# A change to a kernel

A Trainium2 kernel in Tile for eight cores. Each change is traced through the code before it is run; then its result is given, and at the end why.

## The inputs

From the reference program:

~~~python
D_MODEL = 1024
BATCH = 1
SEQ = 256
DEPTH = 2
FOX_HEADS = 8
FOX_HEAD_DIM = 64
FOX_WIDTH = FOX_HEADS * FOX_HEAD_DIM
Q_BLOCK = 128
CONV_CHANNELS = D_MODEL // 2
CONV_WIDTH = 31
MLSTM_HEADS = 8
MLSTM_HEAD_DIM = 128
MLSTM_WIDTH = MLSTM_HEADS * MLSTM_HEAD_DIM
MLSTM_CONV_WIDTH = 4
MLSTM_CHUNK = 64
D_FF = 2816
N_EXPERTS = 8
TOP_K = 2
D_FF_EXPERT = 3584
EPS = 1e-6
IN0_WIDTH = 3 * FOX_WIDTH + FOX_HEADS + 2 * CONV_CHANNELS
IN1_WIDTH = 3 * MLSTM_WIDTH + 2 * MLSTM_HEADS
kernel_name = "fox_conformer_mlstm_moe_hybrid"
_drawn_inputs = setup_float32
def setup_float32(seed: int = 0) -> dict:
    key = jax.random.key(0)
    ks = iter(jax.random.split(key, 32))
    def nrm(shape, scale):
        return jax.random.normal(next(ks), shape, jnp.float32) * scale
    def gain(n):
        return 1.0 + nrm((n,), 0.02)
    D = D_MODEL
    return {
        "x": nrm((BATCH, SEQ, D), 1.0),
        "l0_norm1_g": gain(D),
        "l0_w_in": nrm((D, IN0_WIDTH), D ** -0.5),
        "l0_b_f": 2.0 + nrm((FOX_HEADS,), 0.5),
        "l0_dw_w": nrm((CONV_WIDTH, CONV_CHANNELS), CONV_WIDTH ** -0.5),
        "l0_dw_b": nrm((CONV_CHANNELS,), 0.02),
        "l0_cln_g": gain(CONV_CHANNELS),
        "l0_cln_b": nrm((CONV_CHANNELS,), 0.02),
        "l0_w_out": nrm((FOX_WIDTH + CONV_CHANNELS, D), (FOX_WIDTH + CONV_CHANNELS) ** -0.5),
        "l0_norm2_g": gain(D),
        "l0_w_gate": nrm((D, D_FF), D ** -0.5),
        "l0_w_up": nrm((D, D_FF), D ** -0.5),
        "l0_w_down": nrm((D_FF, D), D_FF ** -0.5),
        "l1_norm1_g": gain(D),
        "l1_w_in": nrm((D, IN1_WIDTH), D ** -0.5),
        "l1_b_i": nrm((MLSTM_HEADS,), 0.1),
        "l1_b_f": 3.0 + nrm((MLSTM_HEADS,), 0.5),
        "l1_conv_w": nrm((MLSTM_CONV_WIDTH, MLSTM_WIDTH), MLSTM_CONV_WIDTH ** -0.5),
        "l1_conv_b": nrm((MLSTM_WIDTH,), 0.02),
        "l1_wq_head": nrm((MLSTM_HEADS, MLSTM_HEAD_DIM, MLSTM_HEAD_DIM), MLSTM_HEAD_DIM ** -0.5),
        "l1_wk_head": nrm((MLSTM_HEADS, MLSTM_HEAD_DIM, MLSTM_HEAD_DIM), MLSTM_HEAD_DIM ** -0.5),
        "l1_hnorm_g": gain(MLSTM_WIDTH),
        "l1_w_out": nrm((MLSTM_WIDTH, D), MLSTM_WIDTH ** -0.5),
        "l1_norm2_g": gain(D),
        "l1_router": nrm((D, N_EXPERTS), D ** -0.5),
        "l1_e_gate": nrm((N_EXPERTS, D, D_FF_EXPERT), D ** -0.5),
        "l1_e_up": nrm((N_EXPERTS, D, D_FF_EXPERT), D ** -0.5),
        "l1_e_down": nrm((N_EXPERTS, D_FF_EXPERT, D), D_FF_EXPERT ** -0.5),
        "final_norm_g": gain(D),
    }
def setup_float32(seed=0):
    import zlib
    import numpy as np
    out = dict(_drawn_inputs(seed))
    spreads = {}
    factors = {'l1_b_i': 64.0,
     'l1_hnorm_g': 2.86,
     'final_norm_g': 7.426,
     'l0_cln_b': 2.674,
     'l1_norm2_g': 6.124}
    for name, (base, spread) in spreads.items():
        noise = np.random.default_rng([zlib.crc32(name.encode()), seed]).standard_normal(out[name].shape)
        drawn = base * np.exp(spread * noise) if base else spread * noise
        out[name] = __import__('jax').numpy.asarray(drawn.astype(out[name].dtype))
    for name, factor in factors.items():
        out[name] = (out[name] * factor).astype(out[name].dtype)
    return out
def setup_inputs():
    return {k: jnp.asarray(v).astype(jnp.bfloat16) for k, v in setup_float32(0).items()}
~~~

## The kernel

This version passes the check below. Parts that the changes do not touch are left out, as marked.

~~~python
import numpy as np
import concourse.bass as bass
import concourse.tile as tile
from concourse import mybir
AF = mybir.ActivationFunctionType
ALU = mybir.AluOpType
AX = mybir.AxisListType
BF, FH, F32, U16 = mybir.dt.bfloat16, mybir.dt.float16, mybir.dt.float32, mybir.dt.uint16
C8 = ("core_a", "core_b", "hbm")
GROUPS = [list(range(8))]
EPS = 1e-6
NEG = -1.0e30
TIERS = (80, 96, 128, 256)
NT = len(TIERS) - 1
def input_shard_spec():
    col, row, vec = (None, C8), (C8, None), (C8,)
    ex = (C8, None, None)
    return {
        "l0_b_f": vec, "l0_dw_w": col, "l0_dw_b": vec, "l0_cln_g": vec, "l0_cln_b": vec,
        "l0_norm2_g": vec, "l1_norm1_g": vec,
        "l0_w_out": col, "l0_w_gate": col, "l0_w_up": col, "l0_w_down": row,
        "l1_b_i": vec, "l1_b_f": vec, "l1_conv_w": col, "l1_conv_b": vec,
        "l1_wq_head": ex, "l1_wk_head": ex, "l1_hnorm_g": vec, "l1_w_out": col,
        "l1_router": row, "l1_e_gate": ex, "l1_e_up": ex, "l1_e_down": ex,
    }
def _consts(nc):
    p = np.arange(128)
    sel4 = np.stack([(p // 16) % 4 == q for q in range(4)])
    return (nc.inline_tensor(np.arange(256, dtype=np.float16)[None], name="iotac"),
            nc.inline_tensor(sel4.astype(np.float16), name="sel4c"),
            nc.inline_tensor(np.eye(8, dtype=np.float32), name="eye8"),
            nc.inline_tensor(((np.arange(16)[:, None] % 2 == 0) == (p[None] >= 64)).astype(np.float32) / 512, name="o512c"))
def kernel(tc, ins, outs):
    nc = tc.nc
    mm = nc.tensor.matmul
    V, S, G = nc.vector, nc.scalar, nc.gpsimd
    SYNC = mybir.DependencyInfo(mybir.DependencyClass.Sync, mybir.DependencyReason.DATA)
    out = outs[0]
    x = ins["x"][0]
    pid = nc.sync.partition_id()
    kiota, ksel4, k8, ko512 = _consts(nc)
    with tc.sbuf_pool(name="sb", bufs=1) as sb, tc.sbuf_pool(name="tmp", bufs=1) as tp, \
            tc.sbuf_pool(name="ew", bufs=7) as ew, tc.psum_pool(name="ps", bufs=4) as pp:
        def T(shape, dt, name, **kw):
            return sb.tile(shape, dt, name=name, **kw)
        def T4(shape, dt, name):
            return sb.tile(shape, dt, name=name, tag="g4k", bufs=5)
        def K1(name):
            return tp.tile([128, 256], F32, name=name, tag="t1k", bufs=8)
        def KH(name):
            return tp.tile([128, 256], FH, name=name, tag="t1h", bufs=6)
        def t_(shape, name, dt=F32):
            return tp.tile(shape, dt, name=name)
        def PS(name, dt=F32, tag="A", bufs=None):
            return pp.tile([128, 512 if dt == F32 else 1024], dt, name=name, tag=tag, bufs=bufs or (4 if tag == "A" else 3))
        def after(i, anchor):
            tc.add_manual_dep(i.ins, anchor.ins.name, SYNC, reason="order")
            return i
        def split(col, name, scale=1.0):
            h = tp.tile([128, 2, col.shape[1]], FH, name=name)
            if scale == 1.0:
                V.tensor_copy(h[:, 0, :], col)
                V.tensor_tensor(h[:, 1, :], col, h[:, 0, :], op=ALU.subtract)
            else:
                V.tensor_scalar(h[:, 0, :], col, scale, None, op0=ALU.mult)
                V.scalar_tensor_tensor(h[:, 1, :], col, scale, h[:, 0, :], op0=ALU.mult, op1=ALU.subtract)
            return h
        def bc(h, part, j):
            return h[:, part, j:j + 1].to_broadcast([128, 128])
        S.preload_act_table_set("natural_log_exp_and_others")
# ... lines 71 to 74 left out
        c16 = T([128, 128], FH, "c16")
        ident = c16[:]
        G.memset(ident, 0.0)
        G.affine_select(out=ident, in_=ident, compare_op=ALU.not_equal, fill=1.0, base=0,
                        pattern=[[-1, 128]], channel_multiplier=1)
# ... lines 80 to 82 left out
        G.affine_select(out=u16, in_=u16, compare_op=ALU.is_ge, fill=0.0, base=0,
                        pattern=[[1, 128]], channel_multiplier=-1)
        zz = T4([128, 512], BF, "zz")
        V.memset(zz[:], 0.0)
        dwr = T([16, 128], BF, "dwr")
        V.memset(dwr[:], 0.0)
        cv = T([128, 14], BF, "cv")
        cf = T([128, 14], F32, "cf")
        V.memset(cv[:], 0.0)
        win0 = ins["l0_w_in"][:, :].rearrange("(k p) c -> p k c", p=128)
        wa = T([128, 8, 4, 64], BF, "wa")
        wv = T([128, 8, 65], BF, "wv")
        for i, off in enumerate((512, 2056, 0, 1544)):
            nc.sync.dma_start(out=wa[:, :, i, :], in_=win0[:, :, bass.ds(pid * 64 + off, 64)])
        nc.sync.dma_start(out=wv[:, :, 0:64], in_=win0[:, :, bass.ds(pid * 64 + 1024, 64)])
        nc.sync.dma_start(out=wv[:, :, 64:65], in_=win0[:, :, bass.ds(pid + 1536, 1)])
        gr = T([16, 128], BF, "gr")
        for i, n in enumerate(("l0_norm1_g", "l1_norm2_g")):
            nc.scalar.dma_start(out=gr[8 * i:8 * i + 8, :], in_=ins[n][:].rearrange("(k p) -> k p", p=128))
        for i in range(2):
            n = 16 - i
            nc.gpsimd.dma_start(out=dwr[0:n, 64 - 64 * i:128 - 64 * i], in_=ins["l0_dw_w"][:, :][i:31:2, :])
        U2 = T([128, 288], FH, "U2")
        G.memset(U2[:], 0.0)
        B0F, DWB, CLG, CLB, BI, BF1, CB1, HNG, G2O, GF, GM = range(11)
        nc.gpsimd.dma_start(out=cv[:, B0F:B0F + 1], in_=ins["l0_b_f"][:].partition_broadcast(128))
        for c, n in ((DWB, "l0_dw_b"), (CLG, "l0_cln_g"), (CLB, "l0_cln_b")):
            for h in range(2):
                nc.gpsimd.dma_start(out=cv[64 * h:64 * h + 64, c:c + 1], in_=ins[n][:].unsqueeze(1))
        cwr = T([4, 128], BF, "cwr")
        iota = T([128, 256], FH, "iota")
        rt = T([128, 8], BF, "rt")
        gf4 = T([4, 256], BF, "gf4")
        sel4 = T([4, 128], FH, "sel4")
        U1 = T([128, 259], FH, "U1")
        G.memset(U1[:, 0:3], 0.0)
        wo0 = T([128, 8, 128], BF, "wo0")
        wg = T([128, 8, 352], BF, "wg")
        wu = T([128, 8, 352], BF, "wu")
        wd = T([128, 3, 1024], BF, "wd")
        w1 = T([128, 8, 386], BF, "w1")
        wif = T([128, 8, 16], BF, "wif")
        wqk = T([128, 2, 128], BF, "wqk")
        wo1 = T([128, 8, 128], BF, "wo1")
        oh = T([128, 8], F32, "oh")
        wor = ins["l0_w_out"][:, :].rearrange("(h r p) c -> h p r c", h=2, p=64)
        win1 = ins["l1_w_in"][:, :].rearrange("(k p) c -> p k c", p=128)
        wgr, wur = (ins[n][:, :].rearrange("(k p) c -> p k c", p=128) for n in ("l0_w_gate", "l0_w_up"))
        bulk = []
        def item(us, dst, src):
            bulk.append((us, dst, src))
        item(0.06, cv[:, GF:GF + 1], ins["l0_norm2_g"][:].unsqueeze(1))
        for h in range(2):
            item(0.73, wo0[64 * h:64 * h + 64, :, :], wor[h])
        smalls = []
        def small(us, dst, src):
            smalls.append((us, dst, src))
        for c, n in ((CB1, "l1_conv_b"), (HNG, "l1_hnorm_g"), (GM, "l1_norm1_g")):
# ... lines 141 to 154 left out
        for m in range(2):
            item(0.8, wd[:, m, :], ins["l0_w_down"][128 * m:128 * m + 128, :])
        item(0.6, wd[0:96, 2, :], ins["l0_w_down"][256:352, :])
        item(1.46, wo1[:], ins["l1_w_out"][:, :].rearrange("(r p) c -> p r c", p=128))
        for i, o in ((1, 0), (0, 130), (2, 258)):
            item(1.46, w1[:, :, o:o + 128], win1[:, :, bass.ds(pid * 128 + 1024 * i, 128)])
        item(0.45, wif[:], win1[:, :, 3072:3088])
        item(0.18, wqk[:, 0, :], ins["l1_wq_head"][0])
        item(0.18, wqk[:, 1, :], ins["l1_wk_head"][0])
        item(0.06, oh[:], k8[bass.ds(pid, 1), :].to_broadcast([128, 8]))
        NCH, FC, NB = 14, 256, 7
        MC = FC // 128
        eg = ins["l1_e_gate"][0].rearrange("(k p) f -> p k f", p=128)
        eu = ins["l1_e_up"][0].rearrange("(k p) f -> p k f", p=128)
        ed = ins["l1_e_down"][0].rearrange("(m p) d -> p m d", p=128)
        chunks = []
        def queue_chunk(c, t=None):
            t = t or [ew.tile([128, 8, FC], BF, name="ewg"), ew.tile([128, 8, FC], BF, name="ewu"),
                 ew.tile([128, MC, 1024], BF, name="ewd")]
            f = slice(c * FC, (c + 1) * FC)
            for d, s in ((t[0], eg[:, :, f]), (t[1], eu[:, :, f])):
                for k in (0, 4):
                    item(0.8, d[:, k:k + 4, :], s[:, k:k + 4, :])
            for m in range(MC):
                item(0.8, t[2][:, m, :], ed[:, c * MC + m, :])
            chunks.append(t)
        for c in range(NB):
            queue_chunk(c)
        def pump(us, anchor=None):
            while bulk and us > 0:
                n, d, s = bulk.pop(0)
                us -= n
                i = nc.sync.dma_start(out=d, in_=s)
                if anchor is not None:
                    after(i, anchor)
        pump(8.0)
        wps = PS("wps", tag="W", bufs=1)
        def warm(n, anchor=None, cols=256):
            for _ in range(n):
                i = mm(wps[:, 0:cols], zz[:, 0:128], zz[:, 0:cols], start=True, stop=True)
                if anchor is not None:
                    after(i, anchor)
        warm(6, cols=512)
        epsc = T([128, 2], F32, "epsc")
        V.memset(epsc[:, 0:1], EPS)
        V.memset(epsc[:, 1:2], 1.0)
        eps, one_c = epsc[:, 0:1], epsc[:, 1:2]
        qs = T([128, 1], F32, "qs")
        V.memset(qs[:], 1.0)
        V.memset(qs[0:64, :], 0.125)
        onesr = T([128, 256], F32, "onesr")
        G.memset(onesr[:], 1.0)
        o512 = T([16, 128], F32, "o512")
        nc.gpsimd.dma_start(out=o512[:], in_=ko512[:, :])
        ysel = T([128, 2], FH, "ysel")
        V.memset(ysel[:], 0.0)
# ... lines 211 to 238 left out
        X3 = bufB[:].bitcast(FH).rearrange("p r (j f) -> p r j f", j=2)
        fin = fint[:]
        shared = [bufA[:], bufB[:], stR[:], st1R[:], st2R[:], fint[:]]
        with tc.collective(replica_groups=GROUPS, shared_outs=shared, sems=11) as cc:
            sems = iter(cc.sems)
            def exchange(dst, src, **kw):
                s = next(sems)
                n = cc.remote_dma_broadcast_einops(dst, src, remote_sem=s, **kw)
                cc.wait_inc(s, n, acquire=[dst])
            def lnexp(dst, ss, n, scale=-0.5):
                S.activation(dst, ss, AF.Ln, bias=eps[0:ss.shape[0]], scale=1.0 / n)
                S.activation(dst, dst, AF.Exp, scale=scale)
# ... lines 251 to 284 left out
            DW = T4([128, 16, 64], FH, "DW")
# ... lines 286 to 315 left out
            y16 = tp.tile([128, 128], FH, name="y16")
            yq = tp.tile([128, 128], BF, name="yq")
            V.tensor_scalar(y16[hi], py[hi, 0:128], cf[hi, DWB:DWB + 1], None, op0=ALU.add)
            V.tensor_scalar(y16[lo], py[hi, 128:256], cf[hi, DWB:DWB + 1], None, op0=ALU.add)
            a_y = S.activation(yq[:], y16[:], AF.Square)
            pst = PS("pst")
            mm(pst[0:2, 0:128], ysel[:], y16[:], start=True, stop=True)
            mm(pst[0:2, 128:256], ysel[:], yq[:], start=True, stop=True)
            st = T([2, 256], F32, "st", tag="row")
            a0 = V.tensor_copy(st[:], pst[0:2, 0:256])
            exchange(stR[:], st[:], repeat="R o f -> S (R o) f")
            pump(5.0, a0)
            pay1 = T([128, 256], FH, "pay1")
            pms = PS("pms", tag="B")
            mm(pms[:, 0:256], o512[:], stR[:], start=True, stop=True)
            HT = lambda n, dt=F32: tp.tile([128, 128], dt, name=n)
            var, dy, yn, sy = HT("var"), HT("dy", FH), HT("yn"), HT("sy")
            S.activation(var[:], pms[:, 0:128], AF.Square)
            V.tensor_tensor(dy[:], y16[:], pms[:, 0:128], op=ALU.subtract)
            V.tensor_tensor(var[:], pms[:, 128:256], var[:], op=ALU.subtract)
            V.tensor_scalar(var[:], var[:], 0.0, None, op0=ALU.max)
            lnexp(var[:], var[:], 1.0)
            V.tensor_tensor(yn[:], dy[:], var[:], op=ALU.mult)
            S.activation(sy[:], yn[:], AF.Exp, bias=cf[:, NLB:NLB + 1], scale=cf[:, NLG:NLG + 1])
            S.activation(sy[:], sy[:], AF.Ln, bias=one_c)
            S.activation(sy[:], sy[:], AF.Exp, scale=-1.0)
# ... lines 342 to 369 left out
            P = T([128, 3, 128], FH, "P")
            PT = T([128, 3, 128], FH, "PT")
# ... lines 372 to 399 left out
            def send_stats(xo, dst, name):
                sq = tp.tile([128, 256], BF, name=name + "q")
                S.activation(sq[:], xo[:], AF.Square)
                pr = PS(name + "p", tag="B")
                mm(pr[0:1, 0:256], ones16[:, 0:1], sq[:], start=True, stop=True)
                row = T([1, 256], F32, name + "w", tag="row")
                a = S.copy(row[:], pr[0:1, 0:256])
                exchange(dst, row[:], repeat="R o f -> S (R o) f")
                return a
            def recv_stats(src, name):
                pr = PS(name + "s", tag="B")
                mm(pr[:, 0:256], o8[:], src, start=True, stop=True)
                r = K1(name + "r")
                lnexp(r[:], pr[:, 0:256], 1024)
                return r
            px1 = PS("px1")
            for r in range(8):
                mm(px1[:, 0:256], wo0[:, r, :], cat[:, r, :], start=r == 0, stop=r == 7)
            pay2 = T([128, 256], FH, "pay2")
            a2 = V.scalar_tensor_tensor(pay2[:], px1[:, 0:256], cf[:, GF:GF + 1], xTg[:], op0=ALU.mult, op1=ALU.add)
            x1o = T([128, 256], F32, "x1o")
            V.tensor_tensor(x1o[:], px1[:, 0:256], xTo[:], op=ALU.add)
            exchange(X1, pay2[:], repeat="R p f -> S p R f")
            warm(14, a2)
            pump(0.8, a2)
            a2 = send_stats(x1o, st1R[:], "n1")
            pump(9.0, a2)
            after(V.tensor_copy(cf[:, BI:GM + 1], cv[:, BI:GM + 1]), a2)
            V.tensor_scalar(cf[:, 11:12], cf[:, CB1:CB1 + 1], -1.0, None, op0=ALU.mult)
            x1g = T([128, 256], F32, "x1g", tag="xTg")
            G.tensor_scalar(x1g[:], x1o[:], cf[:, GM:GM + 1], None, op0=ALU.mult)
            r1 = None
            act = T([128, 3, 256], FH, "act")
            for m in range(3):
                w = 128 if m < 2 else 96
                pg, pu = PS("pg"), PS("pu")
                for k in range(8):
                    mm(pg[0:w, 0:256], wg[:, k, 128 * m:128 * m + w], X1[:, k, :], start=k == 0, stop=k == 7)
                for k in range(8):
                    mm(pu[0:w, 0:256], wu[:, k, 128 * m:128 * m + w], X1[:, k, :], start=k == 0, stop=k == 7)
# ... lines 440 to 478 left out
            Wx = T([128, 8, 144], FH, "Wx")
            after(G.tensor_copy(Wx[:, :, 0:128], wo1[:]), a2)
            pwr3 = pwr[:, 0:64].rearrange("p (r e) -> p r e", r=8)
            V.tensor_copy(Wx[:, :, 128:136], pwr3)
            V.tensor_tensor(Wx[:, :, 136:144], pwr3, Wx[:, :, 128:136], op=ALU.subtract)
            pcw = PS("pcw", tag="B")
            mm(pcw[:, 0:4], cwr[:], ident[0:4, 0:4], start=True, stop=True)
            cwc = T([128, 4], F32, "cwc")
            V.tensor_copy(cwc[:], pcw[:, 0:4])
            pidv = nc.vector.partition_id()
            for i in range(2):
                after(V.tensor_copy(w1[:, :, 128 + i:129 + i], wif[:, :, bass.ds(pidv + 8 * i, 1)]), a3)
            DW1 = T([128, 4, 128], FH, "DW1")
            G.tensor_tensor(DW1[:], ident.unsqueeze(1).to_broadcast([128, 4, 128]),
                            cwc[:].unsqueeze(2).to_broadcast([128, 4, 128]), op=ALU.mult)
            px2 = PS("px2")
            for r in range(8):
                mm(px2[:, 0:256], ident, rv3[:, r, :], start=r == 0, stop=r == 7)
            pay4 = T([128, 256], FH, "pay4")
            a4 = V.scalar_tensor_tensor(pay4[:], px2[:, 0:256], cf[:, GM:GM + 1], x1g[:], op0=ALU.mult, op1=ALU.add)
            x2o = T([128, 256], F32, "x2o")
            V.tensor_tensor(x2o[:], px2[:, 0:256], x1o[:], op=ALU.add)
            exchange(X2, pay4[:], repeat="R p f -> S p R f")
            warm(14, a4)
            pump(0.8, a4)
            a4 = send_stats(x2o, st2R[:], "n2")
            pump(11.0, a4)
            pvi, pu1, po1 = PS("pvi"), PS("pu1"), PS("po1")
            for j in range(2):
                for k in range(8):
                    mm(pvi[:, 130 * j:130 * j + 130], X2[:, k, 128 * j:128 * j + 128], w1[:, k, 0:130], start=k == 0, stop=k == 7)
            for k in range(8):
                mm(pu1[:, 0:256], w1[:, k, 130:258], X2[:, k, :], start=k == 0, stop=k == 7)
# ... lines 512 to 573 left out
            nM = tp.tile([128, 3, 128], F32, name="nM")
# ... lines 575 to 577 left out
            Ew = tp.tile([128, 3, 128], FH, name="Ew")
            S.activation(Ew[:, 0:2, :], nM[:, 0:2, :], AF.Exp, bias=gc[:, 0:1])
            S.activation(Ew[:, 2, :], nM[:, 2, :], AF.Exp, bias=gc[:, 1:2])
            FM = K1("FM")
# ... lines 582 to 591 left out
            x2h = tp.tile([128, 2, 256], FH, name="x2h")
# ... lines 593 to 603 left out
            W = T([128, 3, 128], FH, "W")
# ... lines 605 to 611 left out
            V.tensor_tensor(tt[:], pn[:, 0:256], eo[:], op=ALU.mult)
            den = K1("den")
            S.activation(den[:], pq[:, 0:256], AF.Abs)
            tq = tp.tile([128, 256], BF, name="tq")
            S.activation(tq[:], tt[:], AF.Square)
            V.tensor_tensor(den[:], den[:], FM[:], op=ALU.max)
            V.scalar_tensor_tensor(den[:], den[:], EPS, den[:], op0=ALU.mult, op1=ALU.mult)
            phs = PS("phs", tag="A")
            mm(phs[:, 0:256], ones16, tq[:], start=True, stop=True)
            V.scalar_tensor_tensor(den[:], phs[:, 0:256], 1.0 / 128, den[:], op0=ALU.mult, op1=ALU.add)
            S.activation(den[:], den[:], AF.Ln)
            S.activation(den[:], den[:], AF.Exp, scale=-0.5)
            pay5 = T([128, 256], FH, "pay5")
            a5 = V.scalar_tensor_tensor(pay5[:], tt[:], cf[:, HNG:HNG + 1], den[:], op0=ALU.mult, op1=ALU.mult)
            exchange(HC, pay5[:], repeat="R p f -> S p R f")
            pump(2.0, a5)
            warm(14, a5)
            pay6 = T([128, 2, 146], U16, "pay6")
            p6 = pay6[:, :, 128:146].bitcast(F32)
            xjk = t_([128, 128], "xjk", BF)
            for j in range(2):
                for r in range(8):
                    mm(px3[:, 144 * j:144 * j + 144], HC[:, r, 128 * j:128 * j + 128], Wx[:, r, :], start=False, stop=r == 7 and j == 1)
            for j in range(2):
                S.activation(xjk[:], px3[:, 144 * j:144 * j + 128], AF.Square, accum_out=p6[:, j, 8:9])
            px3v = px3[:, 0:288].rearrange("p (j c) -> p j c", j=2)
            V.tensor_copy(pay6[:, :, 0:128].bitcast(FH), px3v[:, :, 0:128])
            lsh = t_([128, 2, 8], "lsh")
            V.tensor_copy(lsh[:], px3v[:, :, 136:144])
            a6 = V.tensor_tensor(p6[:, :, 0:8], px3v[:, :, 128:136], lsh[:], op=ALU.add)
            exchange(X3r, pay6[:], repeat="R p j f -> S p R j f")
            pump(1000.0, a6)
            warm(26, a6)
            X3l = X3[:, :, :, 128:146].bitcast(F32)
            lg = t_([128, 2, 9], "lg")
            V.tensor_reduce(lg[:], X3l.rearrange("p r j c -> p j c r"), AX.X, ALU.add)
            r3 = t_([128, 2], "r3")
            lnexp(r3[:], lg[:, :, 8], 1024)
            m8 = t_([128, 2, 8], "m8")
            for j in range(2):
                V.max(m8[:, j, :], lg[:, j, 0:8])
            le = t_([128, 2, 8], "le")
            dd = t_([128, 2, 2], "dd")
            lge = t_([128, 2], "lge")
            V.tensor_tensor(le[:], lg[:, :, 0:8], oh[:].unsqueeze(1).to_broadcast([128, 2, 8]), op=ALU.mult)
            V.tensor_reduce(lge[:], le[:], AX.X, ALU.add)
            sl = t_([128, 2], "sl", FH)
            V.tensor_tensor(sl[:], lge[:], m8[:, :, 1], op=ALU.is_ge)
# ... lines 660 to 664 left out
            V.tensor_tensor(dd[:, :, 1], m8[:, :, 1], m8[:, :, 0], op=ALU.subtract)
            V.tensor_tensor(dd[:], dd[:], r3[:].unsqueeze(2).to_broadcast([128, 2, 2]), op=ALU.mult)
            a_e = S.activation(dd[:], dd[:], AF.Exp)
            after(S.preload_act_table_set("silu_and_others"), a_e)
            V.tensor_scalar(dd[:, :, 1], dd[:, :, 1], 1.0, None, op0=ALU.add)
            V.reciprocal(dd[:, :, 1], dd[:, :, 1])
            gt = t_([128, 2], "gt")
            V.tensor_tensor(gt[:], dd[:, :, 0], dd[:, :, 1], op=ALU.mult)
            V.tensor_tensor(gt[:], gt[:], sl[:], op=ALU.mult)
            rsl = t_([128, 2], "rsl_")
            V.tensor_tensor(rsl[:], r3[:], sl[:], op=ALU.mult)
            posb = t_([128, 2], "posb")
            V.tensor_copy(posb[:], pos[:, 0:2])
            X3v = X3[:, :, :, 0:128].rearrange("p (b c) j f -> p b c j f", c=2)
            pres = PS("pres")
            selq = T4([128, 8, 128], FH, "selq")
            G.memset(selq[:], 0.0)
            for q in range(8):
                after(V.tensor_copy(selq[:, q, 16 * q:16 * q + 16], c16[:, bass.ds(pidv * 16, 16)]), a5)
            ET = mybir.EngineType
            tiers_c = T([128, NT], F32, "tiers_c")
            for i in range(NT):
                G.memset(tiers_c[:, i:i + 1], TIERS[i] + 0.5)
            pcnt = PS("pcnt")
            mm(pcnt[:, 0:1], ones16, sl[:, 0:1], start=True, stop=False)
            mm(pcnt[:, 0:1], ones16, sl[:, 1:2], start=False, stop=True)
            tier = T([128, 2], mybir.dt.int32, "tier")
            tmpt = t_([128, 4], "tmpt")
            V.tensor_tensor(tmpt[:, 0:NT], pcnt[:, 0:1].to_broadcast([128, NT]), tiers_c[:], op=ALU.is_gt)
            V.tensor_reduce(tmpt[:, 3:4], tmpt[:, 0:NT], AX.X, ALU.add)
            V.tensor_copy(tier[:, 0:1], tmpt[:, 3:4])
            engs = (ET.PE, ET.Activation, ET.DVE, ET.SP)
# ... lines 697 to 701 left out
            pre = list(chunks)
            def gather(lo, hi_):
                n = hi_ - lo
                for j in range(2):
                    V.tensor_scalar(Pn[:, j, lo:hi_], iota[:, lo:hi_], posb[:, j:j + 1], rsl[:, j:j + 1], op0=ALU.is_equal, op1=ALU.mult)
                for k in range(8):
                    ph = PS("ph")
                    for j in range(2):
                        mm(ph[:, 0:n], X3[:, k, j, 0:128], Pn[:, j, lo:hi_], start=j == 0, stop=j == 1)
                    if k % 2:
                        V.tensor_scalar(hg[:, k, lo:hi_], ph[:, 0:n], g4c[:, k:k + 1], None, op0=ALU.mult)
                    else:
                        S.activation(hg[:, k, lo:hi_], ph[:, 0:n], AF.Copy, scale=g4c[:, k:k + 1])
                for j in range(2):
                    V.tensor_scalar(Pg[:, j, lo:hi_], iota[:, lo:hi_], posb[:, j:j + 1], gt[:, j:j + 1], op0=ALU.is_equal, op1=ALU.mult)
                pgt = PS("pgt", FH)
                for j in range(2):
                    nc.tensor.transpose(pgt[0:n, 128 * j:128 * j + 128], Pg[:, j, lo:hi_], ident)
                V.tensor_copy(PgT[0:n, lo // 128, :], pgt[0:n, 0:256])
            gather(0, 128)
            def moe(C):
                nt = (C + 127) // 128
                chunks[:] = pre
                if nt == 2:
                    gather(128, 256)
                yps = [[PS("yp", tag="B") if t + h < 2 else PS("yp", tag="W", bufs=1) for h in range(2)] for t in range(nt)]
                for c in range(NCH):
                    wgt, wut, wdt = chunks[c]
                    for m in range(MC):
                        pgu = PS("pgu")
                        for wt, o in ((wgt, 0), (wut, 256)):
                            for k in range(8):
                                mm(pgu[:, o:o + C], wt[:, k, 128 * m:128 * m + 128], hg[:, k, 0:C], start=k == 0, stop=k == 7)
                        sgm = tp.tile([128, 256], F32, name="sgm", bufs=2)
                        S.activation(sgm[:, 0:C], pgu[:, 0:C], AF.Silu)
                        av = tp.tile([128, 256], BF, name="av", bufs=3)
                        V.tensor_tensor(av[:, 0:C], sgm[:, 0:C], pgu[:, 256:256 + C], op=ALU.mult)
                        for t in range(nt):
                            n = min(128, C - 128 * t)
                            for h in range(2):
                                mm(yps[t][h][0:n, :], av[:, 128 * t:128 * t + n], wdt[:, m, 512 * h:512 * h + 512],
                                   start=c == 0 and m == 0, stop=c == NCH - 1 and m == MC - 1)
                    if c + NB < NCH:
                        queue_chunk(c + NB, chunks[c])
                        pump(1000.0)
                for t in range(nt):
                    n = min(128, C - 128 * t)
                    for h in range(2):
                        (S.copy if h else V.tensor_copy)(y16_[0:n, t, 512 * h:512 * h + 512], yps[t][h][0:n, :])
                for j in range(2):
                    for h in range(2):
                        pz = PS("pz")
                        for t in range(nt):
                            n = min(128, C - 128 * t)
                            mm(pz[:, :], PgT[0:n, t, 128 * j:128 * j + 128], y16_[0:n, t, 512 * h:512 * h + 512],
                               start=t == 0, stop=t == nt - 1)
                        (S.copy if h else V.tensor_copy)(
                            pay7[:, 4 * j + 2 * h:4 * j + 2 * h + 2, :], pz[:, :].rearrange("p (b f) -> p b f", b=2))
            for i in tc.Switch({e: v for e, v in zip(engs, [tv] * 4)}, len(TIERS)):
                moe(TIERS[i])
            exchange(rv7, pay7[:], rearrange="R (S a) q f -> S (q a) R f")
            for q in range(8):
                j, b = q // 4, q % 4
                mm(pres[:, 0:256], selq[:, q, :], X3v[:, b, :, j, :], start=q == 0, stop=q == 7)
            res = K1("res")
            S.copy(res[:], pres[:, 0:256])
            blk = T([128, 128], F32, "blk")
            i4 = ident.rearrange("p (j b a) -> p j b a", j=2, b=4)
            bt = t_([128, 2, 16], "bt")
            after(V.tensor_reduce(bt[:], i4.rearrange("p j b a -> p j a b"), AX.X, ALU.add), a5)
            V.tensor_copy(blk[:].rearrange("p (j b a) -> p j b a", j=2, b=4),
                          bt[:].unsqueeze(2).to_broadcast([128, 2, 4, 16]))
            pgf = PS("pgf", tag="B")
            mm(pgf[:, 0:256], sel4[:], gf4[:], start=True, stop=True)
            gfb = T([128, 256], F32, "gfb")
            S.copy(gfb[:], pgf[:, 0:256])
            pf = PS("pf")
            for r in range(8):
                mm(pf[:, 0:256], ident, rv7[:, r, :], start=r == 0, stop=r == 7)
            x4 = K1("x4")
            V.tensor_tensor(x4[:], pf[:, 0:256], res[:], op=ALU.add)
            x4q = K1("x4q")
            s4 = t_([128, 1], "s4")
            S.activation(x4q[:], x4[:], AF.Square, accum_out=s4[:])
            p4 = PS("p4", tag="B")
            mm(p4[:, 0:1], blk[:], s4[:], start=True, stop=True)
            r4 = t_([128, 1], "r4")
            lnexp(r4[:], p4[:, 0:1], 1024)
            pay8 = T([128, 256], BF, "pay8")
            V.scalar_tensor_tensor(pay8[:], x4[:], r4[:], gfb[:], op0=ALU.mult, op1=ALU.mult)
            exchange(fin, pay8[:], repeat="R (q a) f -> S (R a) q f", sizes={"q": 8, "a": 16})
        nc.sync.dma_start(out=out[0].rearrange("(j p) d -> p j d", p=128),
                          in_=fin.rearrange("p (j b) f -> p j (b f)", j=2))
~~~

## The check

Each version is built for the chip and then run in the instruction-level simulator with its race detector on. The run must end, and the outputs must be finite and agree with the reference within bounds. A version can fail by a data race, a semaphore race, a deadlock, NaN or inf, wrong values, a read of memory that it has not written, or a refusal by the build. The simulator fills memory that was never written with NaN and refuses most reads of bytes that still belong to an earlier tile. Tile gives a tile its slot at its first write; tiles of one tag take their slots in the order in which the code first writes them, while other ready work may be reordered; a deadlock over slots is found when the kernel is built. The race detector takes semaphore waits and drains, with what follows from them, as order. Queue order serves between TensorE's matmuls and transposes, except in the row-tile case below; on another engine it does not order a compute instruction's write after an earlier compute instruction's read, whatever the distance. It also counts as data races, when nothing orders them, two engines on one PSUM bank and 32-partition quadrant, reads included; two matmuls from different row tiles of one tiling mode into one bank and quadrant; and two Pool instructions in which different Q7 cores both read or both write the same 16 partitions, the cores being counted from each operand's start partition. A wait on an engine's compute instruction covers its earlier compute instructions. Most reads of SBUF or PSUM bytes last written under another tensor's name are refused, padding included.

## Change 1, to the kernel above

~~~diff
--- before.py
+++ after.py
@@ -42,6 +42,7 @@
     with tc.sbuf_pool(name="sb", bufs=1) as sb, tc.sbuf_pool(name="tmp", bufs=1) as tp, \
             tc.sbuf_pool(name="ew", bufs=7) as ew, tc.psum_pool(name="ps", bufs=4) as pp:
         def T(shape, dt, name, **kw):
+            kw.setdefault("bufs", 2 if kw.get("tag") == "pay" else 1)
             return sb.tile(shape, dt, name=name, **kw)
         def T4(shape, dt, name):
             return sb.tile(shape, dt, name=name, tag="g4k", bufs=5)
@@ -90,8 +91,12 @@
         cf = T([128, 14], F32, "cf")
         V.memset(cv[:], 0.0)
         win0 = ins["l0_w_in"][:, :].rearrange("(k p) c -> p k c", p=128)
-        wa = T([128, 8, 4, 64], BF, "wa")
-        wv = T([128, 8, 65], BF, "wv")
+        slotA = sb.tile([128, 6664], BF, name="slotA", tag="slotA")
+        kx = lambda a, n, d: slotA[:, a:a + n].rearrange("p (k c) -> p k c", k=d)
+        wa = slotA[:, 0:2048].rearrange("p (k g c) -> p k g c", k=8, g=4)
+        wv = kx(2048, 520, 8)
+        wo0 = kx(2568, 1024, 8)
+        wd = kx(3592, 3072, 3)
         for i, off in enumerate((512, 2056, 0, 1544)):
             nc.sync.dma_start(out=wa[:, :, i, :], in_=win0[:, :, bass.ds(pid * 64 + off, 64)])
         nc.sync.dma_start(out=wv[:, :, 0:64], in_=win0[:, :, bass.ds(pid * 64 + 1024, 64)])
@@ -116,10 +121,9 @@
         sel4 = T([4, 128], FH, "sel4")
         U1 = T([128, 259], FH, "U1")
         G.memset(U1[:, 0:3], 0.0)
-        wo0 = T([128, 8, 128], BF, "wo0")
-        wg = T([128, 8, 352], BF, "wg")
-        wu = T([128, 8, 352], BF, "wu")
-        wd = T([128, 3, 1024], BF, "wd")
+        slotB = sb.tile([128, 6144], BF, name="slotB", tag="slotB")
+        wg = slotB[:, 0:2816].rearrange("p (k c) -> p k c", k=8)
+        wu = slotB[:, 2816:5632].rearrange("p (k c) -> p k c", k=8)
         w1 = T([128, 8, 386], BF, "w1")
         wif = T([128, 8, 16], BF, "wif")
         wqk = T([128, 2, 128], BF, "wqk")
@@ -162,15 +166,20 @@
         item(0.18, wqk[:, 0, :], ins["l1_wq_head"][0])
         item(0.18, wqk[:, 1, :], ins["l1_wk_head"][0])
         item(0.06, oh[:], k8[bass.ds(pid, 1), :].to_broadcast([128, 8]))
-        NCH, FC, NB = 14, 256, 7
+        NCH, FC, NR, NB = 14, 256, 7, 9
         MC = FC // 128
         eg = ins["l1_e_gate"][0].rearrange("(k p) f -> p k f", p=128)
         eu = ins["l1_e_up"][0].rearrange("(k p) f -> p k f", p=128)
         ed = ins["l1_e_down"][0].rearrange("(m p) d -> p m d", p=128)
         chunks = []
         def queue_chunk(c, t=None):
-            t = t or [ew.tile([128, 8, FC], BF, name="ewg"), ew.tile([128, 8, FC], BF, name="ewu"),
-                 ew.tile([128, MC, 1024], BF, name="ewd")]
+            if t is None and c < NR:
+                t = [ew.tile([128, 8, FC], BF, name="ewg")[:], ew.tile([128, 8, FC], BF, name="ewu")[:],
+                     ew.tile([128, MC, 1024], BF, name="ewd")[:]]
+            elif t is None:
+                n, tag = (6144, "slotB") if c == NR else (6664, "slotA")
+                w = sb.tile([128, n], BF, name="ewx", tag=tag)
+                t = [w[:, 2048 * i:2048 * i + 2048].rearrange("p (k c) -> p k c", k=8 if i < 2 else MC) for i in range(3)]
             f = slice(c * FC, (c + 1) * FC)
             for d, s in ((t[0], eg[:, :, f]), (t[1], eu[:, :, f])):
                 for k in (0, 4):
@@ -325,7 +334,7 @@
             a0 = V.tensor_copy(st[:], pst[0:2, 0:256])
             exchange(stR[:], st[:], repeat="R o f -> S (R o) f")
             pump(5.0, a0)
-            pay1 = T([128, 256], FH, "pay1")
+            pay1 = T([128, 256], FH, "pay1", tag="pay")
             pms = PS("pms", tag="B")
             mm(pms[:, 0:256], o512[:], stR[:], start=True, stop=True)
             HT = lambda n, dt=F32: tp.tile([128, 128], dt, name=n)
@@ -415,7 +424,7 @@
             px1 = PS("px1")
             for r in range(8):
                 mm(px1[:, 0:256], wo0[:, r, :], cat[:, r, :], start=r == 0, stop=r == 7)
-            pay2 = T([128, 256], FH, "pay2")
+            pay2 = T([128, 256], FH, "pay2", tag="pay")
             a2 = V.scalar_tensor_tensor(pay2[:], px1[:, 0:256], cf[:, GF:GF + 1], xTg[:], op0=ALU.mult, op1=ALU.add)
             x1o = T([128, 256], F32, "x1o")
             V.tensor_tensor(x1o[:], px1[:, 0:256], xTo[:], op=ALU.add)
@@ -486,6 +495,7 @@
             cwc = T([128, 4], F32, "cwc")
             V.tensor_copy(cwc[:], pcw[:, 0:4])
             pidv = nc.vector.partition_id()
+            pidg = nc.gpsimd.partition_id()
             for i in range(2):
                 after(V.tensor_copy(w1[:, :, 128 + i:129 + i], wif[:, :, bass.ds(pidv + 8 * i, 1)]), a3)
             DW1 = T([128, 4, 128], FH, "DW1")
@@ -494,7 +504,7 @@
             px2 = PS("px2")
             for r in range(8):
                 mm(px2[:, 0:256], ident, rv3[:, r, :], start=r == 0, stop=r == 7)
-            pay4 = T([128, 256], FH, "pay4")
+            pay4 = T([128, 256], FH, "pay4", tag="pay")
             a4 = V.scalar_tensor_tensor(pay4[:], px2[:, 0:256], cf[:, GM:GM + 1], x1g[:], op0=ALU.mult, op1=ALU.add)
             x2o = T([128, 256], F32, "x2o")
             V.tensor_tensor(x2o[:], px2[:, 0:256], x1o[:], op=ALU.add)
@@ -621,11 +631,21 @@
             V.scalar_tensor_tensor(den[:], phs[:, 0:256], 1.0 / 128, den[:], op0=ALU.mult, op1=ALU.add)
             S.activation(den[:], den[:], AF.Ln)
             S.activation(den[:], den[:], AF.Exp, scale=-0.5)
-            pay5 = T([128, 256], FH, "pay5")
+            pay5 = T([128, 256], FH, "pay5", tag="pay")
             a5 = V.scalar_tensor_tensor(pay5[:], tt[:], cf[:, HNG:HNG + 1], den[:], op0=ALU.mult, op1=ALU.mult)
             exchange(HC, pay5[:], repeat="R p f -> S p R f")
             pump(2.0, a5)
             warm(14, a5)
+            pgf = PS("pgf")
+            after(mm(pgf[:, 0:256], sel4[:], gf4[:], start=True, stop=True), a5)
+            gfb = T([128, 256], F32, "gfb")
+            S.activation(gfb[:], pgf[:, 0:256], AF.Copy, scale=32.0)
+            blk = T([128, 128], F32, "blk")
+            bt = t_([128, 2, 16], "bt")
+            i4 = ident.rearrange("p (j b a) -> p j b a", j=2, b=4)
+            after(V.tensor_reduce(bt[:], i4.rearrange("p j b a -> p j a b"), AX.X, ALU.add), a5)
+            V.tensor_copy(blk[:].rearrange("p (j b a) -> p j b a", j=2, b=4),
+                          bt[:].unsqueeze(2).to_broadcast([128, 2, 4, 16]))
             pay6 = T([128, 2, 146], U16, "pay6")
             p6 = pay6[:, :, 128:146].bitcast(F32)
             xjk = t_([128, 128], "xjk", BF)
@@ -642,6 +662,15 @@
             exchange(X3r, pay6[:], repeat="R p j f -> S p R j f")
             pump(1000.0, a6)
             warm(26, a6)
+            selq = T4([128, 8, 128], FH, "selq")
+            G.memset(selq[:], 0.0)
+            for q in range(8):
+                after(G.tensor_copy(selq[:, q, 16 * q:16 * q + 16], c16[:, bass.ds(pidg * 16, 16)]), a5)
+            X3v = X3[:, :, :, 0:128].rearrange("p (b c) j f -> p b c j f", c=2)
+            pres = PS("pres")
+            for q in range(8):
+                j, b = q // 4, q % 4
+                mm(pres[:, 0:256], selq[:, q, :], X3v[:, b, :, j, :], start=q == 0, stop=False)
             X3l = X3[:, :, :, 128:146].bitcast(F32)
             lg = t_([128, 2, 9], "lg")
             V.tensor_reduce(lg[:], X3l.rearrange("p r j c -> p j c r"), AX.X, ALU.add)
@@ -675,12 +704,6 @@
             V.tensor_tensor(rsl[:], r3[:], sl[:], op=ALU.mult)
             posb = t_([128, 2], "posb")
             V.tensor_copy(posb[:], pos[:, 0:2])
-            X3v = X3[:, :, :, 0:128].rearrange("p (b c) j f -> p b c j f", c=2)
-            pres = PS("pres")
-            selq = T4([128, 8, 128], FH, "selq")
-            G.memset(selq[:], 0.0)
-            for q in range(8):
-                after(V.tensor_copy(selq[:, q, 16 * q:16 * q + 16], c16[:, bass.ds(pidv * 16, 16)]), a5)
             ET = mybir.EngineType
             tiers_c = T([128, NT], F32, "tiers_c")
             for i in range(NT):
@@ -724,71 +747,65 @@
                 chunks[:] = pre
                 if nt == 2:
                     gather(128, 256)
-                yps = [[PS("yp", tag="B") if t + h < 2 else PS("yp", tag="W", bufs=1) for h in range(2)] for t in range(nt)]
-                for c in range(NCH):
-                    wgt, wut, wdt = chunks[c]
-                    for m in range(MC):
-                        pgu = PS("pgu")
-                        for wt, o in ((wgt, 0), (wut, 256)):
-                            for k in range(8):
-                                mm(pgu[:, o:o + C], wt[:, k, 128 * m:128 * m + 128], hg[:, k, 0:C], start=k == 0, stop=k == 7)
-                        sgm = tp.tile([128, 256], F32, name="sgm", bufs=2)
-                        S.activation(sgm[:, 0:C], pgu[:, 0:C], AF.Silu)
-                        av = tp.tile([128, 256], BF, name="av", bufs=3)
-                        V.tensor_tensor(av[:, 0:C], sgm[:, 0:C], pgu[:, 256:256 + C], op=ALU.mult)
-                        for t in range(nt):
-                            n = min(128, C - 128 * t)
-                            for h in range(2):
-                                mm(yps[t][h][0:n, :], av[:, 128 * t:128 * t + n], wdt[:, m, 512 * h:512 * h + 512],
-                                   start=c == 0 and m == 0, stop=c == NCH - 1 and m == MC - 1)
-                    if c + NB < NCH:
+                CP = 128 * nt
+                nb = 512 // CP
+                ybs = [PS("yp", tag="B") if i < 3 else PS("yp", tag="W", bufs=1) for i in range(8 // nb)]
+                yv = [y[:, :].rearrange("p (b c) -> p b c", c=CP) for y in ybs]
+                avs = []
+                def down(s):
+                    c, m = divmod(s, MC)
+                    for b in range(8):
+                        mm(yv[b // nb][:, b % nb, 0:C], chunks[c][2][:, m, 128 * b:128 * b + 128], avs[s][:, 0:C],
+                           start=s == 0 and b % nb == 0, stop=s == NCH * MC - 1 and b % nb == nb - 1)
+                    if m == MC - 1 and c + NB < NCH:
                         queue_chunk(c + NB, chunks[c])
                         pump(1000.0)
+                for s in range(NCH * MC):
+                    c, m = divmod(s, MC)
+                    pgu = PS("pgu")
+                    for w, o in ((0, 0), (1, 256)):
+                        for k in range(8):
+                            mm(pgu[:, o:o + C], chunks[c][w][:, k, 128 * m:128 * m + 128], hg[:, k, 0:C], start=k == 0, stop=k == 7)
+                    sgm = tp.tile([128, 256], F32, name="sgm", bufs=2)
+                    S.activation(sgm[:, 0:C], pgu[:, 0:C], AF.Silu)
+                    avs.append(tp.tile([128, 256], BF, name="av", bufs=4))
+                    V.tensor_tensor(avs[s][:, 0:C], sgm[:, 0:C], pgu[:, 256:256 + C], op=ALU.mult)
+                    if s > 1:
+                        down(s - 2)
+                down(NCH * MC - 2)
+                down(NCH * MC - 1)
+                for i, y in enumerate(yv):
+                    (S.copy if i % 2 else V.tensor_copy)(pay7[:, nb * i:nb * i + nb, 0:C], y[:, :, 0:C])
                 for t in range(nt):
                     n = min(128, C - 128 * t)
+                    pyt = PS("pyt", FH)
+                    for b in range(8):
+                        nc.tensor.transpose(pyt[0:n, 128 * b:128 * b + 128], pay7[:, b, 128 * t:128 * t + n], ident)
                     for h in range(2):
-                        (S.copy if h else V.tensor_copy)(y16_[0:n, t, 512 * h:512 * h + 512], yps[t][h][0:n, :])
-                for j in range(2):
-                    for h in range(2):
+                        (S.copy if h else V.tensor_copy)(y16_[0:n, t, 512 * h:512 * h + 512], pyt[0:n, 512 * h:512 * h + 512])
+                for h in range(2):
+                    for j in range(2):
                         pz = PS("pz")
                         for t in range(nt):
                             n = min(128, C - 128 * t)
                             mm(pz[:, :], PgT[0:n, t, 128 * j:128 * j + 128], y16_[0:n, t, 512 * h:512 * h + 512],
                                start=t == 0, stop=t == nt - 1)
-                        (S.copy if h else V.tensor_copy)(
+                        (S.copy if j else V.tensor_copy)(
                             pay7[:, 4 * j + 2 * h:4 * j + 2 * h + 2, :], pz[:, :].rearrange("p (b f) -> p b f", b=2))
             for i in tc.Switch({e: v for e, v in zip(engs, [tv] * 4)}, len(TIERS)):
                 moe(TIERS[i])
             exchange(rv7, pay7[:], rearrange="R (S a) q f -> S (q a) R f")
-            for q in range(8):
-                j, b = q // 4, q % 4
-                mm(pres[:, 0:256], selq[:, q, :], X3v[:, b, :, j, :], start=q == 0, stop=q == 7)
-            res = K1("res")
-            S.copy(res[:], pres[:, 0:256])
-            blk = T([128, 128], F32, "blk")
-            i4 = ident.rearrange("p (j b a) -> p j b a", j=2, b=4)
-            bt = t_([128, 2, 16], "bt")
-            after(V.tensor_reduce(bt[:], i4.rearrange("p j b a -> p j a b"), AX.X, ALU.add), a5)
-            V.tensor_copy(blk[:].rearrange("p (j b a) -> p j b a", j=2, b=4),
-                          bt[:].unsqueeze(2).to_broadcast([128, 2, 4, 16]))
-            pgf = PS("pgf", tag="B")
-            mm(pgf[:, 0:256], sel4[:], gf4[:], start=True, stop=True)
-            gfb = T([128, 256], F32, "gfb")
-            S.copy(gfb[:], pgf[:, 0:256])
-            pf = PS("pf")
             for r in range(8):
-                mm(pf[:, 0:256], ident, rv7[:, r, :], start=r == 0, stop=r == 7)
-            x4 = K1("x4")
-            V.tensor_tensor(x4[:], pf[:, 0:256], res[:], op=ALU.add)
+                mm(pres[:, 0:256], ident, rv7[:, r, :], start=False, stop=r == 7)
             x4q = K1("x4q")
             s4 = t_([128, 1], "s4")
-            S.activation(x4q[:], x4[:], AF.Square, accum_out=s4[:])
+            S.activation(x4q[:], pres[:, 0:256], AF.Square, accum_out=s4[:])
             p4 = PS("p4", tag="B")
             mm(p4[:, 0:1], blk[:], s4[:], start=True, stop=True)
             r4 = t_([128, 1], "r4")
-            lnexp(r4[:], p4[:, 0:1], 1024)
+            V.tensor_scalar(r4[:], p4[:, 0:1], 1024 * EPS, -0.5, op0=ALU.add, op1=ALU.pow)
             pay8 = T([128, 256], BF, "pay8")
-            V.scalar_tensor_tensor(pay8[:], x4[:], r4[:], gfb[:], op0=ALU.mult, op1=ALU.mult)
+            V.scalar_tensor_tensor(pay8[:], pres[:, 0:256], r4[:], gfb[:], op0=ALU.mult, op1=ALU.mult)
             exchange(fin, pay8[:], repeat="R (q a) f -> S (R a) q f", sizes={"q": 8, "a": 16})
         nc.sync.dma_start(out=out[0].rearrange("(j p) d -> p j d", p=128),
                           in_=fin.rearrange("p (j b) f -> p j (b f)", j=2))
~~~

### Trace

1. Hunks in the diff's order.
   - `T` gets a default `bufs`: 2 for tag "pay", otherwise 1.
   - `wa`, `wv`, `wo0`, `wd` become views of one tile `slotA` [128, 6664] BF; `wg`, `wu` become views of `slotB` [128, 6144].
   - `NB` goes 7→9. Chunks 0–6 stay in pool `ew`; chunk 7 takes a second tile of tag "slotB", chunk 8 one of "slotA".
   - `pay1`, `pay2`, `pay4`, `pay5` share tag "pay" with two slots.
   - `pidg` is added on Pool.
   - `pgf` (now tag A), `gfb` (now times 32), `bt` and `blk` move before `pay6`.
   - `selq` (copies now on Pool) and the eight `pres` matmuls move right after the X3r exchange, with `stop=False`.
   - `moe` computes the down product transposed, pipelined by two steps, staged through `pay7` and transposed back.
   - The tail accumulates `rv7` onto `pres`; `res`, `pf` and `x4` vanish; `r4` uses pow.

2. Slot views. wa = 8·4·64 = 2048 at 0; wv = 8·65 = 520 at 2048; wo0 = 8·128 = 1024 at 2568; wd = 3·1024 = 3072 at 3592; the end is 6664, the exact width. slotB: 2·2816 = 5632 of 6144. The ranges do not overlap, so later DMAs into `wo0` and `wd` do not touch `wa`. Indexing such as `wo0[64 * h:64 * h + 64, :, :]` works on a rearranged view. Closed by the offsets.

3. Second tenants of the slots. Chunk 7 uses columns 0–6143 of a new tile: three pieces of 2048, split k=8, k=8, k=2, giving [8,256], [8,256], [2,1024]. `queue_chunk` writes each whole: halves k=0 and k=4 for two pieces, m=0,1 for the third. Every byte read is written under the new name. Columns 6144–6663 of chunk 8's tile are never read.

4. Can a chunk 7 DMA be emitted before the FFN reads of `wg`? Bulk ahead of chunk 7 includes 7·4.8 = 33.6 plus at least 10 of visible items, so about 44 or more. Visible pumps up to the FFN matmuls: 8 + 5 + 0.8 + 9 = 22.8. Pumps in omitted lines cannot be counted. The pumps known to reach it are the 11.0 after a4, the 2.0 after a5 and the 1000 after a6, all later than the last `wg`, `wu`, `wd` and `wo0` reads that can belong to the FFN. The release depends on all accessors, and those matmuls need nothing from chunk 7. No printed line makes a cycle.

5. Chunk recycling. `pre` has 9 entries. `down(s)` queues c+9 when m==1 and c<5. First: s=3 runs `down(1)`, queues chunk 9 into chunk 0's tiles, and `append` puts it at index 9. Chunk 0's gate reads (s=0,1) and down reads (s=0,1) are already emitted. Middle: `down(5)` at s=7 queues chunk 11. Last: `down(9)` at s=11 queues chunk 13, used from s=26. Each index exists before use, and the overwrite follows earlier reads through tracked dependencies.

6. Pipeline ring. `av` has bufs=4. At trip s, av[s] takes the slot of av[s-4], whose reader `down(s-4)` was emitted at trip s-2. At s=27, `down(25)` runs, then 26 and 27. All 28 steps are covered once; no cycle.

7. Tag "pay". pay4 takes pay1's slot and pay5 takes pay2's. Could a send still be reading? pay4 depends on `rv3`, received from peers that first consumed X1; peers' X1 payloads follow their use of pay1's data. Likewise pay5 follows X2, which follows every peer's receipt of pay2. The receive waits (`cc.wait_inc(s, n, acquire=[dst])`) stand between, and the slot release waits for accessors. pay1's exchange line itself is omitted.

8. PSUM occupancy. `pres` now holds one of four A banks from before the Switch to the end. Remaining A users (`pcnt`, `ph`, `pgt`, `pgu`, `pyt`, `pz`) are each evacuated promptly and share three. Does anything wait for `pres`'s release inside the Switch? Three slots rotate without it, so no. B/W: nt=1 gives nb=4, two B banks; nt=2 gives nb=2, three B and one W. W is free after `warm(26, a6)`. `pgf` is released by `gfb`. Closed.

9. Accumulation bits in `down`. For nt=1, bank 0 takes b=0..3 at columns 0,128,256,384. Only s=0, b=0 has start; the Trainium skill's PSUM page says that first flag clears the bank's bits on the quadrants written, and that later groups on disjoint columns find their bits clear and overwrite. Output covers 128 partitions, so all quadrants are cleared. Would b=1 run before b=0? Both need the same `av` and the same row `m` of `wdt`, and that page says matmuls complete in program order. For nt=2, b=0,1 share a bank with start at b=0, 2, 4, 6. Correct.

10. `pres`: q=0 starts, q=1..7 add, then eight `rv7` identity matmuls with start=False add on the same columns 0–255. No other tile can enter its bank meanwhile, so the bits stay set. The sum equals the old `pf + res`.

11. Down orientation. lhsT = wdt[f, 128 of d], rhs = av[f, C]; the output is [d block b, C]. `pay7[:, nb*i:nb*i+nb, 0:C]` holds it as 8 blocks. The transpose of `pay7[:, b, 128t:128t+n]` gives [n, 128] at pyt column 128b; 8·128 FH = 2 KiB, one bank. With C=80, n=80 and only columns 0–79, which were written, are read. Pairs are aligned with unit step. `y16_` gets rows 0:n, as `pz` reads. `pay7`'s and `y16_`'s declarations are in omitted lines; the transpose needs `pay7` to be FH, which the printed lines do not state, though the sibling payloads into FH buffers are FH.

12. `pay7` is reused as output. The pz copies overwrite blocks the transposes read; each pz needs `y16_` from the transposes of all t for its h, and the tracked write-after-read covers the rest. All of columns 0–255 of the 8 blocks are rewritten by four copies of two blocks: 4j+2h = 0,4,2,6. Complete.

13. Pool copies for `selq`. Operands are SBUF FH, start partition 0, so every core handles its own 16 partitions in memset and copies alike; no cross-core overlap. The dynamic offset uses `pidg`, Pool's own register; columns pidg·16 up to 127 are in bounds. `pres` matmuls wait for them as cross-engine dependencies.

14. Moved early reads. `sel4` and `gf4` are now read after a5. Their loads are in omitted lines, declared beside `cwr`, which is read even earlier. `ident` was built at the start. `blk` and `gfb` are persistent names, unaffected by ring reuse.

15. Norm. p4 sums squares; (p4 + 1024·EPS)^-0.5 = rsqrt(mean + EPS)/32, and `gfb` carries 32. VectorE may read PSUM for `r4`, and `pay8` takes one PSUM tensor input. `s4` comes from ScalarE reading `pres`; `pay8` reads it only after `r4`, which depends on `s4`, so the two engines do not collide.

16. Space. slotA equals the sum of its parts; slotB adds 1 KiB, "pay" saves 1 KiB, `av` adds 0.5 KiB. Growth is small and the total cannot be formed.

17. Weighing. No fault emerged. The riskiest new access is the shared-bank transposed accumulation, closed by `start=s == 0 and b % nb == 0`; next is reuse of slotA and slotB, closed by the release on all accessors. What remains open is `pay7`'s dtype and the pumps in omitted lines. The forecast is that the version passes.

Verdict before the run: it passes the check (chance of passing: 77 in 100).

### Result

The version deadlocked.

~~~text
concourse.bass_interp.DeadlockException: Deadlock detected!
Tile pgu_1180 (needed by I-1177, BassTileSwitchBlock from kernel.py::795) is waiting for a slot of tag 'A' of pool 'ps' (bufs=4); only 1 of that tag's slots is held (by pres_1064), but this control-flow block can't start until as many are free as its body uses.
If the tiles on a line above must be live at the same time, raise bufs= for their tag or give some of them another tag.
Core 0, ins I-4713, InstRemoteDMABroadcastHostgenTriggerAnt from kernel.py::255 deadlocked waiting for instruction I-2892, InstTensorCopy from kernel.py::778 to complete in instruction I-4713
Core 0, ins I-4713, InstRemoteDMABroadcastHostgenTriggerAnt from kernel.py::255 deadlocked waiting for instruction I-2046, InstTensorCopy from kernel.py::793 to complete in instruction I-4713
Core 0, ins I-4713, InstRemoteDMABroadcastHostgenTriggerAnt from kernel.py::255 deadlocked waiting for instruction I-2043, InstTensorCopy from kernel.py::793 to complete in instruction I-4713
Core 0, ins I-4713, InstRemoteDMABroadcastHostgenTriggerAnt from kernel.py::255 deadlocked waiting for instruction I-3761, InstTensorCopy from kernel.py::778 to complete in instruction I-4713
Core 0, ins I-4713, InstRemoteDMABroadcastHostgenTriggerAnt from kernel.py::255 deadlocked waiting for instruction
~~~

## Trying a fix

Block I-1177, the Switch at kernel.py::795, needs slots of tag 'A' for its body, first named as pgu_1180. The tag has 4; pres_1064 holds one, and the block cannot start until as many are free as its body uses. Change 1 writes `pres` before the Switch with `stop=False`, and the `rv7` matmuls and both readers come after it. Those need I-4713, the send of `pay7` from line 255, which waits for arm copies I-2892 (778), I-2046 and I-2043 (793). So `pres` cannot be freed; step 8's three rotating slots do not suffice. The message is cut. The banks are spent: 4 A, 3 B, 1 W, all usable by the 256 arm. The repair must first write `pres` after the join, keeping early `selq` and the joint accumulation. No other printed PSUM tile spans the Switch.

~~~diff
--- before.py
+++ after.py
@@ -668,8 +668,4 @@
                 after(G.tensor_copy(selq[:, q, 16 * q:16 * q + 16], c16[:, bass.ds(pidg * 16, 16)]), a5)
             X3v = X3[:, :, :, 0:128].rearrange("p (b c) j f -> p b c j f", c=2)
-            pres = PS("pres")
-            for q in range(8):
-                j, b = q // 4, q % 4
-                mm(pres[:, 0:256], selq[:, q, :], X3v[:, b, :, j, :], start=q == 0, stop=False)
             X3l = X3[:, :, :, 128:146].bitcast(F32)
             lg = t_([128, 2, 9], "lg")
@@ -796,4 +792,8 @@
                 moe(TIERS[i])
             exchange(rv7, pay7[:], rearrange="R (S a) q f -> S (q a) R f")
+            pres = PS("pres")
+            for q in range(8):
+                j, b = q // 4, q % 4
+                mm(pres[:, 0:256], selq[:, q, :], X3v[:, b, :, j, :], start=q == 0, stop=False)
             for r in range(8):
                 mm(pres[:, 0:256], ident, rv7[:, r, :], start=False, stop=r == 7)
~~~

All four A slots can be free when the Switch starts, and `pres` takes one only after the arm tiles, as in the passing version. `selq` and X3 live across the Switch there too. The sixteen matmuls still form one sum, eight from `selq` and eight from `rv7`, and no buffer is added. A fault hidden behind the deadlock may show in the transposed down product, the pay7 staging or the reused slots, none of which has yet run to the end. Chance of passing: 82 in 100.

The patched version stopped with an error in the simulator.

~~~text
concourse.bass_interp.WorkerFailure: Worker process crashed during simulation: 1 (exit code 1), 2 (exit code 1), 3 (exit code 1), 4 (exit code 1), 5 (exit code 1), 6 (exit code 1), 7 (exit code 1), 8 (exit code 1)
Worker 1 raised NotImplementedError: DVE TensorScalarPtr wait:S[PE_88]>=1156 out=[dt.float32@r4_4728_set:[[1, 128], [1, 1]]] in=[dt.float32@p4_4726_set:[[512, 128], [1, 1]], 0.001024, -0.5] op0=AluOpType.add reverse0=False op1=AluOpType.pow reverse1=False apply_transpose=False is_tensor_scalar_addr=False is_scalar_tensor_tensor=False is_tensor_tensor_scan=False negate_second_output=False  update:S[DVE_88]++1 layer=timed_kernel: pow has no VectorE implementation on trn2 (neuron-cc rejects it); use GpSimd
(The other workers' errors are in this exception's `raised`, and on stderr.)
~~~

### A second try, on top of the first

The first fault is gone: every worker simulated past the Switch and into the tail, and a second fault, which the deadlock had hidden, now shows. The instruction named in the message reads p4_4726, writes r4_4728 and applies add with 0.001024, then pow with -0.5. That is change 1's line `V.tensor_scalar(r4[:], p4[:, 0:1], 1024 * EPS, -0.5, ...)`, since 1024 times 1e-6 is 0.001024. VectorE has no pow on trn2. GpSimd is named as the place for it, but `p4` lies in PSUM, which Pool cannot read. The replaced `lnexp` gives exp(-0.5 ln(p4/1024 + EPS)), 32 times the pow result, so the 32 in `gfb` must go too. No other printed line uses pow.

~~~diff
--- before.py
+++ after.py
@@ -640,5 +640,5 @@
             after(mm(pgf[:, 0:256], sel4[:], gf4[:], start=True, stop=True), a5)
             gfb = T([128, 256], F32, "gfb")
-            S.activation(gfb[:], pgf[:, 0:256], AF.Copy, scale=32.0)
+            S.copy(gfb[:], pgf[:, 0:256])
             blk = T([128, 128], F32, "blk")
             bt = t_([128, 2, 16], "bt")
@@ -804,5 +804,5 @@
             mm(p4[:, 0:1], blk[:], s4[:], start=True, stop=True)
             r4 = t_([128, 1], "r4")
-            V.tensor_scalar(r4[:], p4[:, 0:1], 1024 * EPS, -0.5, op0=ALU.add, op1=ALU.pow)
+            lnexp(r4[:], p4[:, 0:1], 1024)
             pay8 = T([128, 256], BF, "pay8")
             V.scalar_tensor_tensor(pay8[:], pres[:, 0:256], r4[:], gfb[:], op0=ALU.mult, op1=ALU.mult)
~~~

The two ScalarE activations read `p4` and write `r4` as in the version that passed, and the unscaled `gfb` then gives the old norm, still computed early. No tile or byte is added. The simulated run had reached the tail, so the Switch arm that was taken ran through. What can still show is wrong values from the transposed product, or a race that is reported only when the run ends. Chance of passing: 88 in 100.

The patched version passed the check.

The pass confirms both repairs together; neither hunk of the last try was tested alone, and the patched version was not run on a chip. The patch cures both faults, giving up the early `pres` matmuls, the pow form and the 32 in `gfb`. "Every worker simulated past the Switch" is unproven: only worker 1's error is printed. "Must first write `pres` after the join" is too strong: `pres` could take tag W if the arms' fourth `yp` took A.

## Why change 1 failed

The deadlock message gives the deciding rule: a control-flow block waits at its start for as many free slots as its body takes for tiles first written there. Before change 1, `pres` shared tag A too, but its first write stood after the Switch, so it held no slot there. The second rule comes from the simulator's error: VectorE has no pow on trn2. Before the change, `lnexp` formed `r4` on ScalarE.

On a chip. The build stops while the instructions are being ordered, so no program exists and nothing reaches a chip.

The trace in hindsight. Step 8 went wrong: "Three slots rotate without it, so no." It treated the arms as ordinary code that takes slots one at a time and did not count what a block must have free at its start. Each arm draws 28 `pgu` tiles, then `pyt` and `pz`, from the four slots set by `bufs or (4 if tag == "A" else 3)`.

The printed code showed where to look. Change 1 moves the `pres` matmuls across `for i in tc.Switch(...)`, while the `rv7` accumulation stays behind it. Step 8 noted that `pres` is held "from before the Switch to the end" and dropped it there. Step 10 saw the long accumulation only as a question of bits, which it settled correctly.

Step 15 did the algebra of the norm and asked whether VectorE may read PSUM, but not whether it has pow. Its algebra holds; the engine's lack of the operation is the second fault. Step 17's pass rested on steps 8 and 15.

The sums of steps 5, 6 and 16 stand. Step 4 went too far in one place: with the 0.8 after `a4`, the printed pumps come to 36.6 by the 2.0 after `a5`, short of its own figure of about 44. Of the three pumps it names, only the 1000 after `a6` is known to reach chunk 7. That slip does not hurt its conclusion, since a later DMA is only further behind the FFN reads.

To carry over. When a tile's first write moves ahead of a Switch while its last reader stays behind it, count the tag's free slots at the block's start against the slots of that tag that the arms' bodies take for tiles first written there: they must all be free at the start. When a formula moves to another engine, check that the engine has each operation as well as the algebra.
